# A change to a kernel

A Trainium2 kernel in raw Bass. Each change is traced through the code before it is run; then its result is given, and at the end why.

## The inputs

From the reference program:

~~~python
D_MODEL = 1024
BATCH = 1
SEQ = 1024
DEPTH = 2
CHUNK = 64
EPS = 1e-6
CONV_WIDTH = 3
CONV_DIM = D_MODEL // 2
RET_HEADS = 4
RET_HEAD_DIM = (D_MODEL // 2) // RET_HEADS
RET_DIM = RET_HEADS * RET_HEAD_DIM
ROPE_THETA = 10000.0
SB_HEADS = 8
SB_HEAD_DIM = D_MODEL // SB_HEADS
SB_DIM = SB_HEADS * SB_HEAD_DIM
SB_BLOCK = 128
FFN_MULT_OF = 256
D_FF = -(-8 * D_MODEL // (3 * FFN_MULT_OF)) * FFN_MULT_OF
EVEN_IN = 3 * CONV_DIM + 4 * RET_DIM
N_EVEN = (DEPTH + 1) // 2
N_ODD = DEPTH // 2
kernel_name = 'hybrid_conv_retention_stickbreaking_adaln_trunk'
_drawn_inputs = setup_inputs
def setup_inputs(seed: int = 0) -> dict:
    key = jax.random.key(seed)
    ks = jax.random.split(key, 17)
    def nrm(k, shape, fan_in, mult=1.0):
        return jax.random.normal(k, shape, jnp.float32) * (mult * fan_in ** -0.5)
    def gain(k, shape):
        return 1.0 + 0.02 * jax.random.normal(k, shape, jnp.float32)
    return {
        'x': jax.random.normal(ks[0], (BATCH, SEQ, D_MODEL), jnp.float32),
        'c': jax.random.normal(ks[1], (BATCH, D_MODEL), jnp.float32),
        'ada_w': nrm(ks[2], (DEPTH, D_MODEL, 6 * D_MODEL), D_MODEL, 0.5),
        'ada_b': 0.02 * jax.random.normal(ks[3], (DEPTH, 6 * D_MODEL), jnp.float32),
        'norm_mix_g': gain(ks[4], (DEPTH, D_MODEL)),
        'norm_ffn_g': gain(ks[5], (DEPTH, D_MODEL)),
        'ev_w_in': nrm(ks[6], (N_EVEN, D_MODEL, EVEN_IN), D_MODEL),
        'ev_conv_w': nrm(ks[7], (N_EVEN, CONV_WIDTH, CONV_DIM), CONV_WIDTH),
        'ev_ret_norm_g': gain(ks[8], (N_EVEN, RET_DIM)),
        'ev_w_out': nrm(ks[9], (N_EVEN, CONV_DIM + RET_DIM, D_MODEL), CONV_DIM + RET_DIM),
        'od_w_qkv': nrm(ks[10], (N_ODD, D_MODEL, 3 * SB_DIM), D_MODEL),
        'od_q_norm_g': gain(ks[11], (N_ODD, SB_HEAD_DIM)),
        'od_k_norm_g': gain(ks[12], (N_ODD, SB_HEAD_DIM)),
        'od_w_out': nrm(ks[13], (N_ODD, SB_DIM, D_MODEL), SB_DIM),
        'ffn_w_gate': nrm(ks[14], (DEPTH, D_MODEL, D_FF), D_MODEL),
        'ffn_w_up': nrm(ks[15], (DEPTH, D_MODEL, D_FF), D_MODEL),
        'ffn_w_down': nrm(ks[16], (DEPTH, D_FF, D_MODEL), D_FF),
    }
def setup_inputs(seed=0):
    import zlib
    import numpy as np
    out = dict(_drawn_inputs(seed))
    spreads = {}
    factors = {'norm_mix_g': 4.834,
     'norm_ffn_g': 25.08,
     'ev_ret_norm_g': 64.0,
     'od_q_norm_g': 200.0,
     'od_k_norm_g': 200.0,
     'od_w_qkv': 4.283,
     'od_w_out': 4.28}
    for name, (base, spread) in spreads.items():
        noise = np.random.default_rng([zlib.crc32(name.encode()), seed]).standard_normal(out[name].shape)
        drawn = base * np.exp(spread * noise) if base else spread * noise
        out[name] = __import__('jax').numpy.asarray(drawn.astype(out[name].dtype))
    for name, factor in factors.items():
        out[name] = (out[name] * factor).astype(out[name].dtype)
    return out
~~~

## The kernel

This version passes the check below. Parts that the changes do not touch are left out, as marked.

~~~python
from contextlib import ExitStack
import concourse.bass as bass
from concourse import mybir
F32 = mybir.dt.float32
F32R = mybir.dt.float32r
ALU = mybir.AluOpType
ACT = mybir.ActivationFunctionType
P = 128
T = 1024
D = 1024
KT = D // P
H = 512
# ... lines 13 to 21 left out
EPS = 1e-6
HEAD = 128
# ... lines 24 to 67 left out
RET_MISC = [("v", 0)]
for _u in range(UNITS):
    if _u % 2 == 0:
        RET_MISC += [("k", _u), ("s", _u)]
    if _u + 1 < UNITS:
        RET_MISC += [("v", _u + 1)]
    RET_MISC += [("stat", _u), ("ada", _u)]
# ... lines 75 to 81 left out
PHASES = [
    ("start", 1, dict(step=8, misc=2)),
    ("norm0", 1, dict(misc=2)),
    ("conv", 2, dict(slab=6, step=12, misc=1, ada=4)),
    ("ret", 1, dict(slab=16, step=32, misc=len(RET_MISC), ada=32)),
    ("out0", 1, dict(slab=8, step=16)),
    ("norm1", 1, dict(misc=2)),
    ("ffa0", 1, dict()),
    ("ffb0", 1, dict(slab=22, step=112, misc=10, ada=40)),
    ("norm2", 1, dict(misc=2)),
    ("qkv0", 1, dict(slab=3, step=6, misc=6)),
    ("heads", 3, dict(slab=6, step=12, misc=12)),
    ("head6", 1, dict(slab=3, step=6, misc=6)),
    ("head7", 1, dict()),
    ("out1", 1, dict(slab=8, step=16)),
    ("norm3", 1, dict(misc=2)),
# ... lines 98 to 114 left out
    def at(self, kind, phase, i, k):
        static = self.base[phase].get(kind, 0) + k
        return static, static + i * self.per[phase].get(kind, 0)
def build(nc, a):
# ... lines 119 to 121 left out
    with ExitStack() as ctx:
        sem = lambda name: ctx.enter_context(nc.semaphore(name))
        base = (nc.sbuf_base + 63) // 64 * 64
        KB = 1024
        def at(name, off, shape, dt=F32):
            return nc.alloc_sbuf_tensor_at(name, [P] + shape, dt, offset=base + off)
        XO, HO, WO, RO, QO, CO = 0, 32 * KB, 96 * KB, 144 * KB, 152 * KB, 200 * KB
        xT = at("xT", XO, [KT, T])
# ... lines 130 to 136 left out
        ident, ones_mean, ones_head = consts[:, 0, :], consts[:, 3, :], consts[:, 4, :]
        split_c = at("split_c", CO + 3584, [4, P], F32R)
# ... lines 139 to 160 left out
        f_y_ = at("f_y", XO, [4, T])
        f_sil_ = at("f_sil", XO + 16 * KB, [4, T])
        f_hid_ = at("f_hid", XO, [2, T])
        f_stg_ = at("f_stg", XO + 8 * KB, [2, 2, T], F32R)
# ... lines 165 to 168 left out
        f_first = at("f_first", XO + 16 * KB, [4, T])
# ... lines 170 to 173 left out
        ada_raw = [at(f"ada_raw{n}", QO + (37 + 4 * n) * KB, [KT // ADA_PIECES, ADA_COLS]) for n in range(2)]
        ada_acc = at("ada_acc", QO + 45 * KB, [4, P])
        csb = [at(f"csb{n}", QO + 2 * KB * n, [H]) for n in range(2)]
        zb = at("zb", QO + 4 * KB, [2 + T])
        yb = [at(f"yb{n}", QO + 8 * KB + 64 + 2 * KB * n, [H]) for n in range(2)]
        ob = [at(f"ob{n}", QO + 12 * KB + 64 + 2 * KB * n, [H]) for n in range(2)]
        ob_sp = [[at(f"ob_hi{n}", QO + 16 * KB + 64 + 2 * KB * n, [H], F32R),
                  at(f"ob_lo{n}", QO + 20 * KB + 64 + 2 * KB * n, [H], F32R)] for n in range(2)]
        r_q = [[at(f"r_q{p}{n}", QO + (4 * p + 2 * n) * KB, [H], F32R) for n in range(2)] for p in range(2)]
        r_k = [[at(f"r_k{p}{n}", QO + (8 + 4 * p + 2 * n) * KB, [H], F32R) for n in range(2)] for p in range(2)]
        r_v = [[at(f"r_v{p}{n}", QO + (16 + 4 * p + 2 * n) * KB, [RT, P], F32R) for n in range(2)] for p in range(2)]
        r_kn = [at(f"r_kn{n}", QO + (24 + 2 * n) * KB, [RT, P], F32R) for n in range(2)]
        r_qd = [at(f"r_qd{n}", QO + (28 + 2 * n) * KB, [H], F32R) for n in range(2)]
        q_dec = at("q_dec", QO + 32 * KB, [H])
        r_ol = at("r_ol", QO + 34 * KB, [H], F32R)
        r_s = [at(f"r_s{n}", QO + 36 * KB + 512 * n, [P], F32R) for n in range(2)]
        trig = at("trig", XO, [2, T])
        r_t = at("r_t", XO + 8 * KB, [H])
        r_u = at("r_u", XO + 10 * KB, [H])
        r_vsb = at("r_vsb", XO + 12 * KB, [H])
        decay = at("decay", XO + 16 * KB, [H + 4])
        k_dec = at("k_dec", XO + 18 * KB + 64, [RT])
        sg = [at(f"sg{p}", XO + (20 + 2 * p) * KB, [H]) for p in range(2)]
# ... lines 197 to 202 stand in the diff
        r_oh = at("r_oh", WO + 46 * KB, [H], F32R)
        s_qk = [[[at(f"s_{n}{p}{s}", QO + (24 * p + 8 * m + 4 * s) * KB, [T], F32R)
                  for s in range(2)] for m, n in enumerate("qk")] for p in range(2)]
        s_v = [[at(f"s_v{p}{s}", QO + (24 * p + 16 + 4 * s) * KB, [KT, P], F32R)
                for s in range(2)] for p in range(2)]
        s_z = at("s_z", XO, [2, H])
        s_s32 = at("s_s32", XO + 4 * KB, [H])
        s_w32 = at("s_w32", XO + 6 * KB, [2, H])
        s_e = [at(f"s_e{n}", (XO + 10 * KB, WO + 46 * KB)[n], [H]) for n in range(2)]
        s_s = at("s_s", XO + 12 * KB, [SRING, 2, H], F32R)
        s_w = at("s_w", XO + 24 * KB, [2, 2, H], F32R)
        s_raw = [at("s_raw", WO + 32 * KB, [H]), at("s_raw1", WO + 8 * KB, [H])]
        s_sq = [at("s_sq", WO + 34 * KB, [H]), at("s_sq1", WO + 10 * KB, [H])]
        s_r = [at("s_r", WO + 36 * KB, [H]), at("s_r1", WO + 12 * KB, [H])]
        s_t = at("s_t", WO + 38 * KB, [H])
        s_vsb = at("s_vsb", WO + 40 * KB, [H])
        s_osb = at("s_osb", WO + 42 * KB, [2, H])
        s_osp = [[at(f"s_osp{h}{q}", WO + (8 + 4 * h + 2 * q) * KB, [H], F32R) for q in range(2)] for h in range(NH)]
        w_sp3 = at("w_split3", QO + 8 * KB, [2, 2, D], F32R)
        ada_first = [at(f"ada_first{n}", (WO + 16 * KB, HO + 48 * KB, HO + 32 * KB, WO + 32 * KB)[n], [KT, 4 * P]) for n in range(FIRST_ADA)]
        first_acc = [ada_acc, at("ada_acc1", QO + 20 * KB, [4, P])]
        x_junk = at("x_junk", QO, [D])
        x_col = [at(f"x_col{n}", QO + 22 * KB + 64 * n, [KT]) for n in range(4)]
# ... lines 226 to 229 left out
        psM = ctx.enter_context(nc.psum_tensor("psM", [P, H], F32))
# ... lines 231 to 260 left out
        misc_read = sem("misc_read")
# ... lines 262 to 276 left out
        o_split_hi = sem("o_split_hi")
        o_split_part = sem("o_split_part")
        o_split_lo = sem("o_split_lo")
        o_last = sem("o_last")
        out_done = sem("out_done")
        tap = sem("tap")
        ob_hi = sem("ob_hi")
        ob_lo = sem("ob_lo")
        conv_stored = [sem(f"conv_stored{n}") for n in range(2)]
        trig_in = sem("trig_in")
        decay_in = sem("decay_in")
        k_dec_done = sem("k_dec_done")
        rot = sem("rot")
        qk_hi = sem("qk_hi")
        qk_lo = sem("qk_lo")
        qd_mul = sem("qd_mul")
        qd_hi = sem("qd_hi")
        qd_lo = sem("qd_lo")
        kn_hi = sem("kn_hi")
        kn_lo = sem("kn_lo")
        rs_hi = sem("rs_hi")
        r_vhi = sem("r_vhi")
        r_z = sem("r_z")
# ... lines 300 to 305 stand in the diff
        r_olo = sem("r_olo")
        ret_stored = [sem(f"ret_stored{n}") for n in range(2)]
        m_back = [sem(f"m_back{n}") for n in range(NH)]
        fx_out = sem("fx_out")
        fx_back = [sem(f"fx_back{h}") for h in range(NH)]
        fn_ht = sem("fn_ht")
        fn_hi = sem("fn_hi")
        fb_ready = sem("fb_ready")
        fb22_ready = sem("fb22_ready")
        ft_sum = sem("ft_sum")
        ft_hi = sem("ft_hi")
        ft_ready = {n: sem(f"ft{n}_ready") for n in ("t1", "t2", "t3", "t4")}
        fr_in = [sem(f"fr_in{n}") for n in range(4)]
        fw_sum = sem("fw_sum")
        fw_hi = sem("fw_hi")
        fw_ready = sem("fw_ready")
        fp_done = sem("fp_done")
        fe_p1 = sem("fe_p1")
        fe_sil = sem("fe_sil")
        fe_y1 = sem("fe_y1")
        fe_y2 = sem("fe_y2")
        fe_t22 = sem("fe_t22")
        fe_t12 = sem("fe_t12")
# ... lines 329 to 358 left out
        def step_psum(phase, s):
            return psM[:] if (phase, s) == ("out1", 2) else psG[:, bank(phase, s)]
# ... lines 361 to 365 left out
        def M(phase, i, k):
            return C.at("misc", phase, i, k)[1] + 1
        def norm_misc(norm, h):
            return M(norm, 0, h)
        def RM(kind, u):
            return M("ret", 0, RET_MISC.index((kind, u)))
# ... lines 372 to 379 left out
        def slab_src(phase, i, s):
            if phase == "conv":
                return cols(ev_in, ((1, 2, 0)[s % 3] * CONV + (s // 3) * P) + i * (2 * P))
            if phase == "ret":
                return cols(ev_in, 3 * CONV + (2, 0, 1, 3)[s % 4] * RET_HEADS * HEAD + (s // 4) * P)
# ... lines 385 to 392 left out
            return cols(od_in, (s % 3) * SB_HEADS * HEAD + (first + s // 3) * HEAD + i * (2 * HEAD))
        STREAM = [(n, it, per["slab"]) for n, it, per in PHASES if per.get("slab")]
        WINDOW = {"conv": (6,) * 6, "ret": (6,) * 4 + (4,) * 12, "out0": (4, 4, 4, 4, 5, 6, 7, 8), "ffb0": (6,) * 22,
# ... lines 396 to 398 left out
        def SLOT(phase, s):
# ... lines 400 to 403 left out
            if phase == "ret":
# ... lines 405 to 419 left out
        ADA_AFTER = {"conv": {0: (0,), 1: (1,), 3: (2,), 4: (3,)},
                     "ret": {1: (0, 1), 5: (2, 3), 6: (4,), 7: (5,), 8: (6,), 9: (7, 8, 9, 10, 11), 10: (12,), 11: (13,),
# ... lines 422 to 447 left out
        def out_freed(eng, l, slot):
            phase = f"out{l}"
            eng.wait_ge(gemm_done, G(phase, 0, 8 + OUT_SLOTS[phase].index(slot)))
        def f_at(name):
            return 2 * TURN.index(name)
# ... lines 453 to 462 left out
        def source_wait(eng, l, i, b):
# ... lines 464 to 468 left out
            if name in SUM_OF:
                eng.wait_ge(fw_sum, 8 * f_later(l, i) + SUMS.index((SUM_OF[name], m)) + 1)
# ... lines 471 to 482 left out
        def ada_cols_of(phase, i, g):
            first_group, per = {"conv": (4, 1), "ret": (6, 0), "ffb0": (14, 0)}[phase]
# ... lines 485 to 491 left out
        end_banks = [psZ[:, 0], psZ[:, 1], psO[:], psM[:]]
# ... lines 493 to 500 left out
        def _(sp):
            def ada(phase, i, k):
# ... lines 503 to 507 left out
                l = c // MOD if phase == "ret" else 0
# ... lines 509 to 604 left out
            for phase, iters, P_ in STREAM:
# ... lines 606 to 612 left out
                def body(i):
                    for s in range(P_):
# ... lines 615 to 620 left out
                        for k in ADA_AFTER.get(phase, {}).get(s, ()):
                            ada("ret" if phase == "out0" else phase, i, k)
# ... lines 623 to 637 left out
        def _(pool):
            pool.sem_inc(slab_ready, RAW)
            def o_split(hd, h):
# ... lines 641 to 651 left out
                for q, part in enumerate(parts):
                    pool.wait_ge(o_split_hi, 2 * n + q + 1)
                    got = nc.gpsimd.tensor_tensor(lo[:, part], s_osb[:, h, part], hi[:, part].bitcast(F32), ALU.subtract)
                    got.then_inc((o_last if final else o_split_lo) if q else o_split_part, 1)
            for phase, iters, P_ in STREAM:
                def body(i):
                    for s in range(P_):
# ... lines 659 to 695 left out
                        for q in range(QUARTERS):
                            part = slice(q * D // QUARTERS, (q + 1) * D // QUARTERS)
                            pool.wait_ge(hi_done, QUARTERS * n + (q + 1))
                            lo = nc.gpsimd.tensor_tensor(slot[:, 1, part], raw[:, part], slot[:, 0, part].bitcast(F32), ALU.subtract)
# ... lines 700 to 710 left out
        def _(pe):
# ... lines 712 to 721 left out
            def misc(phase, i, k, mms):
                pe.wait_ge(misc_read, M(phase, i, k) - 1)
                for mm in mms:
                    got = mm()
                got.then_inc(misc_done, 1)
# ... lines 727 to 752 left out
            def ada_group(phase, i):
                def one(g, mk):
                    pieces = C.at("ada", phase, i, ADA_PIECES * (g + 1))[1]
                    pe.wait_ge(ada_step, ADA_FREE + 2 * pieces)
                    misc(phase, i, mk, [lambda k=k: nc.tensor.matmul(
                        psM[:, k:k + 1], ada_acc[:, k], consts[:, 5, 0:1], start=True, stop=True)
                        for k in range(4)])
                return one
            def norm_pe(norm, h):
                g = 2 * int(norm[-1]) + h
                pe.wait_ge(n_add, KT * (g + 1))
                misc(norm, 0, norm_misc(norm, h) - norm_misc(norm, 0), [lambda: nc.tensor.matmul(psM[:], ones_mean, n_sum[:], start=True, stop=True)])
            pe.wait_ge(const_in, 16 * 9)
            misc("start", 0, 0, [lambda: nc.tensor.transpose(psM[:, 0:P], vecA_raw[:], ident)])
            misc("start", 0, 1, [lambda: nc.tensor.transpose(psM[:, 0:26], vecB_raw[0:26, :], consts[0:26, 0, 0:26])])
# ... lines 768 to 772 left out
            def first_cols(n, q):
                pe.wait_ge(ada_first_sum, min(KT * (2 * n + q + 1), FIRST_SUMS))
                for k in range(4):
                    mm = nc.tensor.matmul(psM[:, 4 * n + 8 * q + k:4 * n + 8 * q + k + 1], first_acc[q][:, k], consts[:, 5, 0:1], start=True, stop=True)
                if q:
                    mm.then_inc(misc_done, 1)
            def first_direct():
                pe.wait_ge(ada_first_in[7], 16)
                for k in range(4):
                    for kt in range(4, KT):
                        nc.tensor.matmul(psM[:, 16 + k:17 + k], ada_first[3][:, kt, P * k:P * k + P], c_act[:, kt:kt + 1],
# ... lines 784 to 790 left out
            pe.wait_ge(misc_read, M("norm0", 0, 0) - 1)
# ... lines 792 to 794 left out
            def first_conv():
# ... lines 796 to 818 left out
                pe.wait_ge(misc_read, M("norm0", 0, 1) - 1)
# ... lines 820 to 839 left out
            def ret_piece(u, kind, part):
                i, h = divmod(u, NH)
                s = 4 * u + kind
                proj("ret", 0, s, 4 * i + kind, h, hT, part=part)
                if part == 1 and h == 1:
                    used("ret", 0, s)
            def v_turn(u):
                bank_wait(pe, "ret", 0, 4 * u)
                misc("ret", 0, RET_MISC.index(("v", u)), [lambda j=j: nc.tensor.transpose(
                    psM[:, P * j:P * j + P], r_vsb[:, P * j:P * j + P], ident) for j in range(RT)])
            def k_turn(u):
                pe.wait_ge(rot, 6 * u + 6)
                misc("ret", 0, RET_MISC.index(("k", u)), [lambda j=j: nc.tensor.transpose(
                    psM[:, H - P - P * j:H - P * j], r_t[:, P * j:P * j + P], ident) for j in range(RT)])
            def state(u):
                pe.wait_ge(kn_lo, u // 2 + 1)
                pe.wait_ge(misc_read, RM("v", u))
                misc("ret", 0, RET_MISC.index(("s", u)), [lambda j=j: three(
                    psM[:, 0:P], [q[:, RT - 1 - j, :] for q in r_kn], [q[:, j, :] for q in r_v[u % 2]], j == 0, j == RT - 1)
                    for j in range(RT)])
            def scores(u, t):
                n = RT * u + t
                if t == 0:
                    pe.wait_ge(qk_lo, 2 * u + 2)
                three(psZ[:, n % 2, P * t:], [q[:, P * t:P * t + P] for q in r_k[u % 2]],
                      [q[:, P * t:] for q in r_q[u % 2]], True, True).then_inc(r_z, 1)
            def o_free(u):
                if u:
                    pe.wait_ge(r_ocp, 2 * u - 1)
            def inter(u):
                pe.wait_ge(qd_lo, u // 2 + 1)
                pe.wait_ge(misc_read, RM("s", u - 1))
                o_free(u)
                three(psO[:], [q[:] for q in r_s], [q[:] for q in r_qd], True, False, skip_group_check=True)
            def pv(u, t):
                n = RT * u + t
                pe.wait_ge(r_wst, ONE + 3 * n + 3)
                if t == 0:
                    pe.wait_ge(misc_read, RM("v", u))
                    if u % 2 == 0:
                        o_free(u)
                wt = r_wp[:, n % RPAR]
# ... lines 882 to 890 stand in the diff
                        if k == 0:
                            pe.wait_ge(m_back[h], 32)
                        if k == KT - 1:
                            pe.wait_ge(r_olo, UNITS - 1 + h)
                    else:
                        if k == 0:
                            pe.wait_ge(o_back[h], 32)
                        if k == KT - 1:
                            pe.wait_ge(o_last, h + 1)
                proj(phase, 0, 8 * h + m, m, h, hT, part=part, ready=ready if m == 0 else None, only=only)
            def ret_fill(u, n):
                if u + 1 < UNITS:
                    ret_piece(u + 1, n // 2, n % 2)
                else:
                    out_piece("out0", 0, n // 2, n % 2)
            def ret_phase(u):
                ret_piece(u, 3, 0)
                ret_piece(u, 3, 1)
                scores(u, 0)
                scores(u, 1)
                if u % 2 == 0:
                    k_turn(u)
                ret_fill(u, 0)
                if u % 2:
                    inter(u)
                pv(u, 0)
                scores(u, 2)
                ret_fill(u, 1)
                pv(u, 1)
                scores(u, 3)
                ret_fill(u, 2)
                if u % 2 == 0:
                    state(u)
                pv(u, 2)
                ret_fill(u, 3)
                if u + 1 < UNITS:
# ... lines 927 to 934 stand in the diff
            ret_piece(0, 1, 0)
            ret_piece(0, 1, 1)
            v_turn(0)
            ret_piece(0, 2, 0)
            ret_piece(0, 2, 1)
            for u in range(UNITS):
                ret_phase(u)
            def out_proj(phase, norm, begun=0):
                for h in range(NH):
                    for m in range(KT):
                        if h == 0 and m < begun:
                            continue
                        out_piece(phase, h, m)
                        if h == 1:
                            used(phase, 0, 8 + m, m == KT - 1)
                            if m == STAT:
                                norm_pe(norm, 0)
            def out_turn(e):
                t, k4 = END[e]
                if e >= 4:
                    pe.wait_ge(end_read[e % 4], e // 4)
                for j in range(4):
                    mm = nc.tensor.transpose(end_banks[e % 4][:, P * j:P * j + P], xT[:, 4 * k4 + j, P * t:P * t + P], ident)
                mm.then_inc(end_done, 1)
            def gate_up(l):
# ... lines 960 to 964 left out
                first_banks = [psG[:, 0], psG[:, 1], psG[:, 2], psG[:, 3], psZ[:, 0], psZ[:, 1], psO[:], psM[:]]
# ... lines 966 to 982 left out
                def first_bank_free(e, m):
                    if e < 2:
                        bank_wait(pe, out_phase, 0, 12 + 2 * e + m)
                    elif e == 3:
                        if m:
                            pe.wait_ge(misc_read, norm_misc(norm, 1))
                        elif l == 0:
                            pe.wait_ge(r_ocp, 2 * UNITS)
# ... lines 991 to 1024 left out
            def down(phase, next_norm=None):
# ... lines 1026 to 1030 left out
                for j, pairs in enumerate(DOWN_TURNS):
                    for turn_pass in range(2):
                        h = down_half(j, turn_pass)
                        for m in range(KT):
# ... lines 1035 to 1040 left out
                            for x, pair in enumerate(pairs):
                                slab = DOWN_SLABS.index((pair, m // 4))
# ... lines 1043 to 1053 left out
                            if phase == "ffb0" and s in ADA_COLS_AT:
                                ada_group(phase, 0)(ADA_COLS_AT.index(s), ADA_COLS_AT.index(s))
# ... lines 1056 to 1073 left out
            def qkv_misc(phase, i, off, e, head):
                hd = head[0] + i * head[1]
                s, h, n = qkv_step(phase, e)
                if s < 2:
                    pe.wait_ge(s_raw_cp, 4 * hd + (n + 1))
                    sq = s_sq[qk_pair(phase, n)]
                    misc(phase, i, 2 * off + e, [lambda: nc.tensor.matmul(psM[:], ones_head, sq[:], start=True, stop=True)])
                else:
                    bank_wait(pe, phase, i, 2 * off + e)
                    misc(phase, i, 2 * off + e, [lambda j=j: nc.tensor.transpose(psM[:, P * j:P * j + P], s_vsb[:, P * j:P * j + P], ident)
                                                 for j in range(4)])
            def z_tile(par, hd, t):
# ... lines 1086 to 1096 left out
                if diag:
                    mm = nc.tensor.matmul(zb_[:, c0:c0 + P], split_c[:, 0], split_c[:, 3], start=False, stop=True, skip_group_check=True)
                mm.then_inc(s_zd, 1)
            def cum_tile(hd, t):
# ... lines 1101 to 1103 left out
                for n in range(2):
                    mm = nc.tensor.matmul(zbank[t % ZRING][:, c0:], split_c[:, 1], s_s[:, t % SRING, n, c0:], start=False, stop=n == 1, skip_group_check=True)
                mm.then_inc(s_cum, 1)
            def run_tile(hd, t):
# ... lines 1108 to 1112 left out
                for n in range(2):
                    mm = nc.tensor.matmul(s_run[:, c0:], split_c[:, 2], s_s[:, t % SRING, n, c0:], start=j == 4 * h + 3 and n == 0, stop=n == 1, skip_group_check=True)
                mm.then_inc(s_ones, 1)
            def pv_tile(par, hd, t, wait_v=None):
# ... lines 1117 to 1119 left out
                if t == 0:
                    pe.wait_ge(misc_read, hd * 6 + (C.base["qkv0"]["misc"] + 6))
# ... lines 1122 to 1142 left out
            def head(phase, i, off, hd, hd_next, par):
# ... lines 1144 to 1146 left out
                def stat(t):
                    if t in DONE:
                        qkv_misc(phase, i, off, DONE[t], hd_next)
                for t in range(1, NT):
                    slot(hd, par, t, True, lambda: fill(t), lambda: stat(t))
                slot(hd + 1, 1 - par, 0, False, misc_step=lambda: stat(NT), before=hd)
# ... lines 1153 to 1164 left out
            for k in range(KT):
                first_qkv((3, 4), k)
                if k in (1, 3, 6):
                    first_misc((1, 3, 6).index(k))
# ... lines 1169 to 1199 left out
        def _(act):
# ... lines 1201 to 1215 left out
            def fn(o, i_, f, **kw):
                return nc.scalar.activation(o, i_, f, **kw)
            def load_set(n):
                nc.scalar.add_instruction(mybir.InstLoadActFuncSet(name=nc.get_next_instruction_name(), act_func_set_id=n))
            def norm_hi(norm, h, k):
# ... lines 1221 to 1223 left out
                if which:
                    act.wait_ge(fn_ht, 16 * l + KT * h + k + 1)
                    fn(hT[0][:, h, k], xT[:, k, half(h)], ACT.Identity, bias=sh).then_inc(fn_hi, 1)
                    return
                act.wait_ge(n_ht, e + 1)
                fn(hT[0][:, h, k], n_t[k % 2][:], ACT.Identity, bias=sh).then_inc(n_hi, 1)
            def norm_squares(norm, h, x_wait, tiles_after=lambda m: ()):
                g = 2 * int(norm[-1]) + h
                for k in range(KT):
# ... lines 1233 to 1235 left out
                    fn(n_sq[k % 2][:], xT[:, k, half(h)], ACT.Square).then_inc(n_sqd, 1)
                    for tile in tiles_after(k):
                        norm_hi(norm, 0, tile)
            def norm_root(norm, h):
# ... lines 1240 to 1244 left out
                fn(n_r[:], psM[:], ACT.Ln, bias=EPS).then_inc(n_rs, 1)
                act.wait_ge(n_rs, 2 * g + 1)
                fn(n_r[:], n_r[:], ACT.Exp, scale=-0.5).then_inc(n_rs, 1)
# ... lines 1248 to 1257 left out
            fn(vecA[:], psM[:, 0:P], ACT.Copy).then_inc(misc_read, 1)
            act.wait_ge(misc_done, 2)
            fn(vecB[:], psM[:, 0:26], ACT.Copy).then_inc(misc_read, 1)
            act.wait_ge(misc_read, 2)
            fn(c_e[:], vecB[:, B_C:B_C + KT], ACT.Exp, scale=-1.0).then_inc(c_steps, 1)
            def x_squares(h):
                act.wait_ge(x_nat_in[h], 16)
                for n in range(4 * h, 4 * h + 4):
                    if n:
                        act.wait_ge(x_sq, n)
                    fn(x_junk[:], x_nat[:, n], ACT.Square, accum_out=x_col[0][:, n:n + 1]).then_inc(x_sq, 1)
            def x_column_root(h):
                c = slice(4 * h, 4 * h + 4)
                act.wait_ge(x_sq, 4 * h + 4)
                fn(x_col[1][:, c], x_col[0][:, c], ACT.Ln, scale=1.0 / D, bias=EPS).then_inc(x_rs, 1)
                act.wait_ge(x_rs, 2 * h + 1)
                fn(x_col[1][:, c], x_col[1][:, c], ACT.Exp, scale=-0.5).then_inc(x_rs, 1)
            def x_diagonal(h):
                act.wait_ge(x_newt, 5 * h + 5)
                for j in range(4):
                    fn(x_diag[h][:, j], ident, ACT.Copy, scale=x_col[1][:, 4 * h + j:4 * h + j + 1]).then_inc(x_dg, 1)
# ... lines 1279 to 1330 left out
            def v_copy(u):
                act.wait_ge(gemm_done, G("ret", 0, 4 * u))
                fn(r_vsb[:], psG[:, bank("ret", 4 * u)], ACT.Copy).then_inc(bank_read[bank("ret", 4 * u)], 1)
            def v_high(u):
# ... lines 1335 to 1337 left out
                fn(r_v[u % 2][0][:], psM[:].rearrange("p (j c) -> p j c", c=P), ACT.Copy).then_inc(r_vhi, 1)
            def gate_silu(u):
                act.wait_ge(gemm_done, G("ret", 0, 4 * u + 3))
                fn(sg[u % 2][:], psG[:, bank("ret", 4 * u + 3)], ACT.Silu).then_inc(bank_read[bank("ret", 4 * u + 3)], 1)
# ... lines 1342 to 1363 left out
            def ret_phase(u):
# ... lines 1365 to 1368 left out
                if u + 1 == UNITS:
                    act.wait_ge(qk_lo, 2 * UNITS)
                    x_reload(0)
                load_set(SILU_SET)
                gate_silu(u)
                if u >= UNITS - 2:
                    m_reload(h)
                load_set(LN_EXP_SET)
                if h == 0:
                    act.wait_ge(misc_read, RM("k", u))
                    fn(r_kn[0][:], r_u[:].rearrange("p (j c) -> p j c", c=P), ACT.Copy).then_inc(kn_hi, 1)
                if 0 < u < UNITS - 1:
                    out_low_store(u - 1)
                if u + 1 < UNITS:
                    v_copy(u + 1)
                if h == 0:
                    act.wait_ge(misc_done, RM("s", u))
                    fn(r_s[0][:], psM[:, 0:P], ACT.Copy).then_inc(rs_hi, 1)
                if u + 1 < UNITS:
                    v_high(u + 1)
                act.wait_ge(r_pv, RT * u + RT)
                if u:
                    act.wait_ge(r_on, 2 * u - 1)
# ... lines 1392 to 1401 stand in the diff
                    act.wait_ge(qd_mul, i + 1)
                    fn(r_qd[0][:], r_u[:], ACT.Copy).then_inc(qd_hi, 1)
                elif i + 1 < RET_HEADS:
                    act.wait_ge(r_wst, ONE + 3 * RT * (u + 1))
                    decays(i + 1)
            v_copy(0)
            qk_high(0, 0)
            for h in range(NH):
                act.wait_ge(conv_stored[h], 32 * 4)
            v_high(0)
            for u in range(UNITS):
                ret_phase(u)
            out_high(UNITS - 1)
            act.wait_ge(r_olo, UNITS)
            x_reload(4)
            def gate_up(l, x_wait):
                norm = f"norm{2 * l + 1}"
                def x_spill(h, ks):
                    act.dma_start(x_dram.rearrange("k p t -> p k t")[:, ks, half(h)], xT[:, ks, half(h)]).then_inc(fx_out, 16)
                def w_high(loc):
                    i, b = f_place(loc)
                    if i >= PAIRS:
                        return
                    source_wait(act, l, i, b)
# ... lines 1426 to 1554 left out
            def qkv_first(phase, i, off, e, head):
# ... lines 1556 to 1559 left out
                if m < 2:
# ... lines 1561 to 1568 left out
                    fn(sq[:], raw[:], ACT.Square).then_inc(s_raw_cp, 1)
# ... lines 1570 to 1575 left out
            def qkv_second(phase, i, off, e, par, head):
# ... lines 1577 to 1579 left out
                if m < 2:
                    root = s_r[qk_pair(phase, n)]
                    fn(root[:], psM[:], ACT.Ln, bias=EPS).then_inc(misc_read, 1)
                    act.wait_ge(misc_read, M(phase, i, 2 * off + e))
                    fn(root[:], root[:], ACT.Exp, scale=-0.5).then_inc(s_rs, 1)
                else:
                    fn(s_v[par][0][:, 4 * h:4 * h + 4, :], psM[:].rearrange("p (j c) -> p j c", c=P), ACT.Copy).then_inc(s_vhi, 1)
            def soft(hd, t):
# ... lines 1588 to 1595 left out
                fn(buf, buf, ACT.Exp, scale=-1.0).then_inc(s_act, 1)
                act.wait_ge(s_act, nt * 3 + 2)
                fn(buf, buf, ACT.Ln, bias=1.0).then_inc(s_act, 1)
            def weights(hd, t):
# ... lines 1600 to 1603 left out
                if t in LATER:
# ... lines 1605 to 1607 left out
                    fn(s_e[LATER.index(t) % 2][:, c1:], s_run[:, c1:], ACT.Exp).then_inc(s_er, 1)
# ... lines 1609 to 1681 left out
        def _(dve):
# ... lines 1683 to 1689 left out
            def split(o, i_, hi_sem, hi_n, lo_sem, add=None):
                V.tensor_copy(o[0], i_).then_inc(hi_sem, 1)
                dve.wait_ge(hi_sem, hi_n)
                V.tensor_tensor(o[1], i_, o[0].bitcast(F32), ALU.subtract).then_inc(lo_sem, 1)
# ... lines 1694 to 1705 left out
            def ada_cols(phase, i, mk, c):
                dve.wait_ge(misc_done, M(phase, i, mk))
                at_ = bass.ds(c, 4)
                V.tensor_tensor(mod[:, at_], psM[:, 0:4], vecA[:, at_], ALU.add).then_inc(misc_read, 1)
# ... lines 1710 to 1714 left out
            class Norm:
# ... lines 1716 to 1725 left out
                def newton(self, h):
# ... lines 1727 to 1729 left out
                    V.scalar_tensor_tensor(nt[:], psM[:], EPS, n_r[:], ALU.add, ALU.mult).then_inc(misc_read, 1)
                    dve.wait_ge(misc_read, norm_misc(self.norm, h))
# ... lines 1732 to 1735 left out
                def low(self, h, k):
# ... lines 1737 to 1740 left out
                    if which:
                        dve.wait_ge(fn_hi, 16 * l + KT * h + k + 1)
                        V.scalar_tensor_tensor(lo, xT[:, k, half(h)], sh, hi.bitcast(F32), ALU.add, ALU.subtract).then_inc(fb22_ready if h else fb_ready, 1)
                        return
                    dve.wait_ge(n_hi, e + 1)
                    V.scalar_tensor_tensor(lo, n_t[k % 2][:], sh, hi.bitcast(F32), ALU.add, ALU.subtract).then_inc(h_ready, 1)
# ... lines 1747 to 1775 left out
            V.tensor_copy(split_c[:, 0:3], consts[:, 0:3]).then_inc(c_split, 1)
            V.tensor_copy(split_c[:, 3], consts[:, 6]).then_inc(c_split, 1)
# ... lines 1778 to 1784 left out
            V.tensor_scalar(qg[:, 0:1], vecB[:, B_Q:B_Q + 1], HEAD ** -0.5, None, ALU.mult).then_inc(c_steps, 1)
# ... lines 1786 to 1801 left out
            def x_newton(h):
# ... lines 1803 to 1805 left out
                V.tensor_scalar(v, x_col[0][:, c], 1.0 / D, EPS, ALU.mult, ALU.add).then_inc(x_newt, 1)
# ... lines 1807 to 1814 left out
            def first_mod(n):
                c = 4 * n
                dve.wait_ge(misc_done, M("norm0", 0, n))
                V.tensor_tensor(mod[:, KT + c:KT + c + 4], psM[:, 8 + c:12 + c], vecA[:, KT + c:KT + c + 4], ALU.add).then_inc(first_scale, 1)
                dve.wait_ge(first_scale, n + 1)
                if n:
                    scale = mod[:, KT + c:KT + c + 4]
                    V.tensor_tensor(scale, psM[:, 16:20], scale, ALU.add).then_inc(first_scale, 1)
                    dve.wait_ge(first_scale, 3)
                V.tensor_tensor(mod[:, c:c + 4], psM[:, c:c + 4], vecA[:, c:c + 4], ALU.add).then_inc(misc_read, 1)
# ... lines 1825 to 1827 left out
                dve.wait_ge(misc_read, M("norm0", 0, n))
# ... lines 1829 to 1899 left out
            def rotate(u, m):
                h, r = u % 2, 2 * u + m
                b = bank("ret", 4 * u + 1 + m)
                ps, cs, sn = psG[:, b], trig[:, 0, half(h)], trig[:, 1, half(h)]
                dve.wait_ge(gemm_done, G("ret", 0, 4 * u + 1 + m))
# ... lines 1905 to 1913 left out
                bank_wait(dve, "ret", 0, 4 * u + 1 + m)
                V.tensor_tensor(r_t[:], r_t[:], r_u[:], ALU.add).then_inc(rot, 1)
            def qk_low(u, m):
# ... lines 1917 to 1919 left out
                V.tensor_tensor(lo[:], r_t[:], hi[:].bitcast(F32), ALU.subtract).then_inc(qk_lo, 1)
# ... lines 1921 to 1923 left out
            def q_decayed_low(u):
                dve.wait_ge(qd_hi, u // 2 + 1)
                V.tensor_tensor(r_qd[1][:], r_u[:], r_qd[0][:].bitcast(F32), ALU.subtract).then_inc(qd_lo, 1)
            def k_decayed(u):
                dve.wait_ge(k_dec_done, u // 2 + 1)
                dve.wait_ge(misc_done, RM("k", u))
                V.tensor_tensor(r_u[:].rearrange("p (j c) -> p j c", c=P), psM[:].rearrange("p (j c) -> p j c", c=P),
                                k_dec[:].unsqueeze(2).to_broadcast((P, RT, P)), ALU.mult).then_inc(misc_read, 1)
            def k_decayed_low(u):
                dve.wait_ge(kn_hi, u // 2 + 1)
                V.tensor_tensor(r_kn[1][:], r_u[:].rearrange("p (j c) -> p j c", c=P), r_kn[0][:].bitcast(F32), ALU.subtract).then_inc(kn_lo, 1)
            def state_low(u):
                dve.wait_ge(rs_hi, u // 2 + 1)
                V.tensor_tensor(r_s[1][:], psM[:, 0:P], r_s[0][:].bitcast(F32), ALU.subtract).then_inc(misc_read, 1)
            def v_low(u):
                dve.wait_ge(r_vhi, u + 1)
                V.tensor_tensor(r_v[u % 2][1][:], psM[:].rearrange("p (j c) -> p j c", c=P), r_v[u % 2][0][:].bitcast(F32), ALU.subtract).then_inc(misc_read, 1)
            def weight(u, t):
                n = RT * u + t
                dve.wait_ge(r_z, n + 1)
                dve.wait_ge(r_wst, ONE + 3 * n)
                V.tensor_tensor(r_w32[:, P * t:], psZ[:, n % 2, P * t:], decay[:, 0:H - P * t], ALU.mult).then_inc(r_wst, 1)
                dve.wait_ge(r_wst, ONE + 3 * n + 1)
                if n >= RPAR:
                    dve.wait_ge(r_pv, n - RPAR + 1)
                split([r_wp[:, n % RPAR, q, P * t:] for q in range(2)], r_w32[:, P * t:], r_wst, ONE + 3 * n + 2, r_wst)
            def finish(u):
                i, h = divmod(u, NH)
                dve.wait_ge(r_rs, u + 1)
                dve.wait_ge(r_olo, u)
                V.scalar_tensor_tensor(r_o32[:], r_osb[:], vecB[:, B_RET + i:B_RET + i + 1], r_r[:], ALU.mult, ALU.mult).then_inc(r_on, 1)
                dve.wait_ge(r_on, 2 * u + 1)
                bank_wait(dve, "ret", 0, 4 * u + 3)
                V.tensor_tensor(r_o32[:], r_o32[:], sg[h][:], ALU.mult).then_inc(r_on, 1)
            def out_low(u):
                i, h = divmod(u, NH)
                dve.wait_ge(r_ohi, u + 1)
                if u < UNITS - 2:
                    if u:
                        dve.wait_ge(ret_stored[1 - h], 32 * ((u + 1) // 2))
                    hi, lo = r_oh[:], r_ol[:]
# ... lines 1965 to 1970 stand in the diff
                if h == 0:
                    dve.wait_ge(decay_in, 32 * (i + 1))
                    V.tensor_scalar(k_dec[:], decay[:, P:H + 1:P], HEAD ** 0.5, None, ALU.mult).then_inc(k_dec_done, 1)
                qk_low(u, 1)
                if u:
                    finish(u - 1)
                ada("ret", 0, 4 * u)
                weight(u, 0)
                if u:
                    out_low(u - 1)
                if h == 0:
                    k_decayed(u)
                weight(u, 1)
                if h == 0:
                    k_decayed_low(u)
                weight(u, 2)
                ada("ret", 0, 4 * u + 1)
                weight(u, 3)
                if h == 0:
                    state_low(u)
                ada("ret", 0, 4 * u + 2)
                if u + 1 < UNITS:
                    v_low(u + 1)
# ... lines 1994 to 1999 stand in the diff
                    if h == 0:
                        q_decayed_low(u + 1)
                ada_cols("ret", 0, RET_MISC.index(("ada", u)), ada_cols_of("ret", 0, u))
            rotate(0, 0)
            v_low(0)
            qk_low(0, 0)
            for u in range(UNITS - 1):
                ret_phase(u)
            def out_step(phase, s):
                l = int(phase[-1])
                h, m = divmod(s, KT)
                b = bank(phase, s)
                if s in (0, 4):
                    dve.wait_ge(x_back[s // 4], 16 * (l + 1))
                g1 = l * MOD + 2 * KT + m
                dve.wait_ge(gemm_done, G(phase, 0, s))
                V.scalar_tensor_tensor(xT[:, m, half(h)], step_psum(phase, s), mod[:, g1:g1 + 1], xT[:, m, half(h)], ALU.mult, ALU.add).then_inc(bank_read[b], 1)
            def w_low(l, loc):
                i, b = f_place(loc)
                if i >= PAIRS:
                    return
                slot, src = f_w[:, loc % WRING], f_source(i, b)
                dve.wait_ge(fw_hi, LAYER_BLOCKS * l + loc + 1)
                V.tensor_tensor(slot[:, 1], src, slot[:, 0].bitcast(F32), ALU.subtract).then_inc(fw_ready, 1)
            def w_sum(l, i, n):
# ... lines 2025 to 2032 left out
                elif name == "s3":
                    dve.wait_ge(fr_in[m], 16 * (g + 1))
                    sum_ = V.tensor_tensor(a21, a21, a11, ALU.subtract)
                elif name == "s2":
                    dve.wait_ge(fw_sum, before + SUMS.index(("s1", m)) + 1)
                    dve.wait_ge(fw_ready, f_block(l, i, m) + 1)
                    sum_ = V.tensor_tensor(a11, s1, a11, ALU.subtract)
                else:
                    dve.wait_ge(fw_sum, before + SUMS.index(("s2", m)) + 1)
                    dve.wait_ge(fw_ready, f_block(l, i, 2 + m) + 1)
                    sum_ = V.tensor_tensor(a12, a12, a11, ALU.subtract)
                sum_.then_inc(fw_sum, 1)
            def out_dve(phase, norm, begun=0):
# ... lines 2046 to 2060 left out
                def t_sum(name, k):
                    if name == "t1":
                        dve.wait_ge(fb22_ready, KT * l + k + 1)
                        sum_ = V.tensor_tensor(n12[k], n12[k], n11[k], ALU.subtract)
                    elif name == "t2":
                        dve.wait_ge(ft_sum, 16 * l + k + 1)
                        sum_ = V.scalar_tensor_tensor(f_t2[:, k], n22[k], sh[4 + k], n12[k], ALU.add, ALU.subtract)
                    elif name == "t3":
                        dve.wait_ge(ft_sum, 16 * l + 4 + k + 1)
                        sum_ = V.scalar_tensor_tensor(n11[k], n11[k], sh[k], f_t2[:, k], ALU.add, ALU.subtract)
                    else:
                        sum_ = V.scalar_tensor_tensor(n21[k], n21[k], sh[4 + k], f_t2[:, k], ALU.add, ALU.subtract)
                    sum_.then_inc(ft_sum, 1)
                def t_low(name, k):
# ... lines 2075 to 2079 left out
                    V.tensor_tensor(lo, src, hi.bitcast(F32), ALU.subtract).then_inc(ft_ready[name], 1)
                def first_hidden(e):
# ... lines 2082 to 2086 left out
                    V.tensor_tensor(first_hid, first_sil, (psG[:, 1], psG[:, 3], psZ[:, 1], psM[:])[e], ALU.mult).then_inc(fe_hid, 1)
                def first_low(e):
                    dve.wait_ge(fe_hi, 4 * f_turn(l, 0) + e + 1)
                    V.tensor_tensor(first_stg[:, 1], first_hid, first_stg[:, 0].bitcast(F32), ALU.subtract).then_inc(fe_lo, 1)
# ... lines 2091 to 2140 left out
            def gate_up_dve(l):
# ... lines 2142 to 2151 left out
                def hid_low(i, e):
                    dve.wait_ge(fe_hi, 4 * f_turn(l, i) + e + 1)
                    V.tensor_tensor(f_stg[e % 2][1], f_hid[e % 2], f_stg[e % 2][0].bitcast(F32), ALU.subtract).then_inc(fe_lo, 1)
# ... lines 2155 to 2195 left out
            def down_dve(phase, norm=None, gains=None):
                l = int(phase[-1])
                for j in range(len(DOWN_TURNS)):
                    final = j == len(DOWN_TURNS) - 1
                    for turn_pass in range(2):
# ... lines 2201 to 2206 left out
                        for m in range(KT):
# ... lines 2208 to 2214 left out
                            if norm and s in ADA_COLS_AT:
                                group = ADA_COLS_AT.index(s)
                                ada_cols(phase, 0, group, ada_cols_of(phase, 0, group))
                            if norm and s in ADA_AT:
                                ada(phase, 0, ADA_AT.index(s))
# ... lines 2220 to 2224 left out
                                        norm.add(0, KT - 2)
                                        norm.add(0, KT - 1)
                                    if m == 1:
                                        gains()
                                        norm.newton(0)
                                    for k in FINAL_TILES.get(m, ()):
                                        norm.h_tile(0, k)
                        if norm and final and h == 1:
                            norm.add(h, KT - 2)
                            norm.add(h, KT - 1)
                            norm.h_tile(0, KT - 1)
                            dve.wait_ge(h_ready, KT * norm.q + KT - 1)
                            norm.newton(1)
            u = UNITS - 1
            rotate(u, 1)
            qk_low(u, 1)
            finish(u - 1)
            ada("ret", 0, 4 * u)
            weight(u, 0)
            out_low(u - 1)
            weight(u, 1)
            ada("ret", 0, 4 * u + 1)
            weight(u, 2)
# ... lines 2248 to 2253 stand in the diff
            out_low(u)
            ada_cols("ret", 0, RET_MISC.index(("ada", u)), ada_cols_of("ret", 0, u))
            dve.wait_ge(misc_read, C.base["norm1"]["misc"])
            mod_gain(0, 1, 3)
            out_dve("out0", Norm("norm1"), 2)
            def gains():
                dve.wait_ge(misc_read, C.base["norm2"]["misc"])
                mod_gain(1, 0, 4)
                mod_gain(1, 1, 5)
            gate_up_dve(0)
            norm2 = Norm("norm2")
            down_dve("ffb0", norm2, gains)
            def qkv_dve(phase, i, off, e, par, head):
                hd = head[0] + i * head[1]
                m, h, n = qkv_step(phase, e)
                if m < 2:
                    n0 = hd * 12 + 3 * n
                    dve.wait_ge(s_rs, hd * 4 + (n + 1))
                    dve.wait_ge(s_qk3, n0)
                    gain = qg[:, 0:1] if m == 0 else vecB[:, B_K:B_K + 1]
                    pair = qk_pair(phase, n)
                    V.scalar_tensor_tensor(s_t[:], s_raw[pair][:], gain, s_r[pair][:], ALU.mult, ALU.mult).then_inc(s_qk3, 1)
                    dve.wait_ge(s_qk3, n0 + 1)
                    split([q[:, half(h)] for q in s_qk[par][m]], s_t[:], s_qk3, n0 + 2, s_qk3)
                else:
                    dve.wait_ge(s_vhi, hd * 2 + (h + 1))
                    vv = slice(4 * h, 4 * h + 4)
                    V.tensor_tensor(s_v[par][1][:, vv], psM[:].rearrange("p (j c) -> p j c", c=P), s_v[par][0][:, vv].bitcast(F32), ALU.subtract).then_inc(misc_read, 1)
            def softplus(hd, t):
# ... lines 2283 to 2297 left out
                V.tensor_tensor(s_s[:, t % SRING, 1, c0:], s_s32[:, c0:], s_s[:, t % SRING, 0, c0:].bitcast(F32), ALU.subtract).then_inc(s_sp, 1)
            def wsplit(hd, t):
# ... lines 2300 to 2304 left out
                if t in LATER:
# ... lines 2306 to 2308 left out
                    V.tensor_tensor(w32, w32, s_e[LATER.index(t) % 2][:, c1:], ALU.mult).then_inc(s_wm, 1)
# ... lines 2310 to 2356 left out
def shape_constants():
# ... lines 2358 to 2365 left out
    consts[:, 4] = 1 / HEAD
    consts[:, 5] = 1
    consts[:, 6] = np.where(i[:, None] >= i[None, :], f(-1e30), f(0))
    inv = f(1) / (f(10000.0) ** (np.arange(0, HEAD, 2, dtype=f) / f(HEAD)))
# ... lines 2370 to 2375 left out
    decay = np.where(seen, np.exp(np.abs(u - j) * log_g[:, None, None]), 0) * HEAD ** -0.5
# ... lines 2377 to 2389 left out
~~~

## The check

Each version is built for the chip and then run in the instruction-level simulator with its race detector on. The run must end, and the outputs must be finite and agree with the reference within bounds. A version can fail by a data race, a semaphore race, a deadlock, NaN or inf, wrong values, a read of memory that it has not written, or a refusal by the build. The simulator fills memory that was never written with NaN and refuses most reads of bytes that still belong to an earlier tile. The race detector takes semaphore waits and drains, with what follows from them, as order. Queue order serves between TensorE's matmuls and transposes, except in the row-tile case below; on another engine it does not order a compute instruction's write after an earlier compute instruction's read, whatever the distance. It also counts as data races, when nothing orders them, two engines on one PSUM bank and 32-partition quadrant, reads included; two matmuls from different row tiles of one tiling mode into one bank and quadrant; and two Pool instructions in which different Q7 cores both read or both write the same 16 partitions, the cores being counted from each operand's start partition. A wait on an engine's compute instruction covers its earlier compute instructions. Most reads of SBUF or PSUM bytes last written under another tensor's name are refused, padding included.

## Change 1, to the kernel above

~~~diff
--- before.py
+++ after.py
@@ -197,6 +197,8 @@
         r_w32 = at("r_w32", XO + 24 * KB, [H])
         r_osb = at("r_osb", XO + 26 * KB, [H])
         r_osq = at("r_osq", XO + 28 * KB, [H])
+        r_osql = at("r_osql", XO + 28 * KB, [H], F32R)
+        r_osqh = at("r_osqh", XO + 24 * KB, [H], F32R)
         r_r = at("r_r", XO + 30 * KB, [H])
         r_wp = at("r_wp", WO + 32 * KB, [RPAR, 2, H], F32R)
         r_o32 = at("r_o32", WO + 44 * KB, [H])
@@ -300,6 +302,8 @@
         r_wst = sem("r_wst")
         r_pv = sem("r_pv")
         r_ocp = sem("r_ocp")
+        r_osqh_in = sem("r_osqh_in")
+        r_osql_in = sem("r_osql_in")
         r_rs = sem("r_rs")
         r_on = sem("r_on")
         r_ohi = sem("r_ohi")
@@ -882,9 +886,10 @@
                 three(psO[:, P * t:], [q[:, t, :] for q in r_v[u % 2]], [wt[:, q, P * t:] for q in range(2)],
                       t == 0 and u % 2 == 0, t == RT - 1, skip_group_check=True).then_inc(r_pv, 1)
             def ret_stat(u):
-                pe.wait_ge(r_ocp, 2 * u + 2)
-                misc("ret", 0, RET_MISC.index(("stat", u)), [lambda: nc.tensor.matmul(
-                    psM[:], ones_head, r_osq[:], start=True, stop=True)])
+                pe.wait_ge(r_osql_in, u + 1)
+                misc("ret", 0, RET_MISC.index(("stat", u)), [
+                    lambda: nc.tensor.matmul(psM[:], split_c[:, 2], r_osqh[:], start=True, stop=False),
+                    lambda: nc.tensor.matmul(psM[:], split_c[:, 2], r_osql[:], start=False, stop=True)])
             def out_piece(phase, h, m, part=None, only=None):
                 def ready(k):
                     if phase == "out0":
@@ -927,8 +932,8 @@
                     v_turn(u + 1)
                 pv(u, 3)
                 ret_fill(u, 4)
+                ret_fill(u, 5)
                 ret_stat(u)
-                ret_fill(u, 5)
                 ada_group("ret", 0)(u, RET_MISC.index(("ada", u)))
             ret_piece(0, 0, 0)
             ret_piece(0, 0, 1)
@@ -1392,10 +1397,11 @@
                 fn(r_osb[:], psO[:], ACT.Copy).then_inc(r_ocp, 1)
                 act.wait_ge(r_ocp, 2 * u + 1)
                 fn(r_osq[:], r_osb[:], ACT.Square).then_inc(r_ocp, 1)
+                fn(r_osqh[:], r_osb[:], ACT.Square).then_inc(r_osqh_in, 1)
                 if u + 1 < UNITS:
                     qk_high(u + 1, 0)
                 act.wait_ge(misc_done, RM("stat", u))
-                fn(r_r[:], psM[:], ACT.Ln, bias=EPS).then_inc(misc_read, 1)
+                fn(r_r[:], psM[:], ACT.Ln, scale=-1.0 / HEAD, bias=EPS).then_inc(misc_read, 1)
                 act.wait_ge(misc_read, RM("stat", u))
                 fn(r_r[:], r_r[:], ACT.Exp, scale=-0.5).then_inc(r_rs, 1)
                 if h == 0:
@@ -1965,6 +1971,9 @@
                 else:
                     hi, lo = hT[0][:, h, KT - 1], hT[1][:, h, KT - 1]
                 V.tensor_tensor(lo, r_o32[:], hi.bitcast(F32), ALU.subtract).then_inc(r_olo, 1)
+            def square_low(u):
+                dve.wait_ge(r_osqh_in, u + 1)
+                V.tensor_tensor(r_osql[:], r_osq[:], r_osqh[:].bitcast(F32), ALU.subtract).then_inc(r_osql_in, 1)
             def ret_phase(u):
                 i, h = divmod(u, NH)
                 rotate(u, 1)
@@ -1994,6 +2003,7 @@
                     rotate(u + 1, 0)
                     if h == 0:
                         q_decayed(u + 1)
+                square_low(u)
                 ada("ret", 0, 4 * u + 3)
                 if u + 1 < UNITS:
                     qk_low(u + 1, 0)
@@ -2248,6 +2258,7 @@
             ada("ret", 0, 4 * u + 2)
             weight(u, 3)
             ada("ret", 0, 4 * u + 3)
+            square_low(u)
             out_step("out0", 0)
             out_step("out0", 1)
             finish(u)
~~~

### Trace

1. Hunks in order.
 - Buffers: `r_osql` (F32R) at XO+28 KB, the bytes of `r_osq`; `r_osqh` (F32R) at XO+24 KB, the bytes of `r_w32`. Each is 512×4 = 2 KB.
 - Semaphores `r_osqh_in` and `r_osql_in`.
 - PE `ret_stat`: waits on `r_osql_in` instead of `r_ocp`; two F32R matmuls with `split_c[:, 2]` into psM instead of one with `ones_head`.
 - PE `ret_phase`: `ret_fill(u, 5)` goes ahead of `ret_stat(u)`.
 - ACT: a second Square into `r_osqh`; Ln gets `scale=-1.0 / HEAD`.
 - DVE: new `square_low`, called in `ret_phase` and in the written-out last unit.

2. Does ACT's write of `r_osqh` hit `r_w32` while DVE still reads it? For u=0, `weight(0,3)` has n=3 and its low half raises `r_wst` to ONE+12. `pv(0,3)` waits for `ONE + 3 * n + 3`, the same value, then increments `r_pv` to 4. ACT waits `act.wait_ge(r_pv, RT * u + RT)`, which is 4, before its copy and both squares. The wait on the low subtraction also covers the earlier DVE copy and multiply. For u=1 the numbers are ONE+24 and 8. The chain closes the question.

3. The other direction: `weight(u+1,0)` writes `r_w32` over `r_osqh`, which `square_low(u)` and the first stat matmul read. DVE queue order alone does not order that write after the reads. `weight` first waits `dve.wait_ge(r_z, n + 1)`, which for u=0 is r_z ≥ 5. That increment is on `scores(1,0)`, which PE issues in `ret_phase(1)`, after `ret_stat(0)`; MATMULs start and complete in program order, as the Trainium skill's TensorE page states. `ret_stat(0)` itself waited on `r_osql_in` ≥ 1, so DVE's own read is ordered too. The last unit has no later `weight`.

4. `square_low` waits only on `r_osqh_in`, yet reads `r_osq`. ACT issues the `r_osq` Square before the `r_osqh` Square, and a wait on an ACT compute instruction covers its earlier compute instructions. Both operands are therefore visible. The subtraction is in place: output and first input have equal addresses, equal 4-byte elements and step 1, so no shifted overlap arises. `tensor_tensor` has no 2-port mode, so no second half runs ahead.

5. Names. `r_osq` is wholly rewritten by ACT as `r_osq` each unit before `square_low` reads it; the bytes then become `r_osql`, which PE reads under that name. `r_osqh` is wholly written by ACT and read as `r_osqh` by DVE and PE. `weight(u+1,t)` reads only the `P * t:` columns of `r_w32` that it has just written. No stale-name read appears.

6. ACT overwriting `r_osq`, `r_osqh` and `r_osb` in unit u+1: ACT has passed `act.wait_ge(misc_done, RM("stat", u))`, which follows both stat matmuls, which follow `square_low(u)`, which follows the second Square's read of `r_osb`. That also covers ACT's write after its own read. `finish` still guards `r_osb` through `r_on`.

7. `split_c` in the retention phase: is it written by then? DVE's `V.tensor_copy(split_c[:, 0:3], consts[:, 0:3])` is issued long before `square_low`, and the wait on `r_osql_in` covers it. At CO+3584 it lies outside the XO, WO and QO buffers shown. Both matmul operands are F32R, 128×128 and 128×512, one PSUM bank out.

8. Value of `split_c[:, 2]`. The fill of `consts[:, 2]` is left out. `run_tile` multiplies the split softplus by this matrix and ACT applies `ACT.Exp` to `s_run` without a scale to decay weights, which fits a matrix of −1. Then the psM sum is −Σx² and `scale=-1.0 / HEAD` makes it +mean, so Ln sees mean+EPS as before. The high part plus the remainder keeps the precision, and −1 is exact.

9. PSUM group. `misc` issues start=True, stop=False, then start=False, stop=True back to back, and increments on the second. Nothing else writes psM between. ACT reads after `misc_done`.

10. Deadlock, middle unit. DVE reaches `square_low(u)` after `rotate(u+1,0)`, whose GEMM ends in `ret_fill(u,3)`, ahead of `pv(u,3)`. `pv(u,3)` needs `weight(u,3)`, already issued. ACT's `r_on` ≥ 2u−1 comes from `finish(u-1)`, earlier on DVE. PE's fills 4 and 5 are kind 2 of unit u+1; the bank is taken at part 0, which already preceded `ret_stat`, so moving part 1 forward adds no bank dependency. PE then waits for `square_low`, which waits on nothing behind it. After it, `qk_low(u+1,0)` needs `qk_high(u+1,0)`, placed on ACT before the stat wait, and `q_decayed_low` needs ACT past the stat, which DVE has already released. `ada(…, 4u+3)` precedes `ada_cols`, and `ada_group` follows `ret_stat`, so no loop forms.

11. Last unit. Fills 4 and 5 are `out_piece("out0", 0, 2, ·)`; `ready if m == 0` means no `r_olo` wait there. `square_low` sits before `out_step("out0", 0)` and waits on `r_pv` only through ACT. ACT's `x_reload(4)` overwrites XO+16 KB upward after `act.wait_ge(r_olo, UNITS)`; by then `misc_done` for the stat and `finish` have passed, so the new buffers are dead.

12. The removed wait `r_ocp, 2 * u + 2`: `o_free` keeps its own `2 * u - 1`, and `first_bank_free` keeps `2 * UNITS`. The second Square does not touch `r_ocp`, so its counts hold. Each new semaphore has one incrementer and counts once per unit. The total number of semaphores cannot be formed from the visible lines.

13. Weighing: no fault found. The riskiest access is the `r_osqh` alias on `r_w32`, closed by `dve.wait_ge(r_z, n + 1)` one way and `act.wait_ge(r_pv, RT * u + RT)` the other. What remains is the unseen value of `consts[:, 2]`. The forecast is a pass.

Verdict before the run: it passes the check (chance of passing: 88 in 100).

### Result

The version passed the check. It also gave the right result on a Trainium2 chip.

## Why change 1 passed

A near version failed with a data race:

~~~text
RaceCondition: Single-core race (core 0)
WRITE(r_osqh_153) without proper synchronization with prior op WRITE(xT_49) that updates x_back0 to 16, but this WRITE only waited on x_back0 >= 0. The prior op is SDMA packets on HWDGE queue of Activation (qActDynamicHW) engines 0,1,2,3,4,5,6,7,8,9,10,11,12,13,14,15 (#49 on engine 0).
Prior Instruction I-15202 : ACT DMACopy wait:S[qk_lo]>=16 out=[dt.float32@xT_49_set:[[8192, 128], [1024, 4], [1, 1024]]] in=[dt.float32@x_spill_set:[[1024, 128], [131072, 4], [1, 1024]]] queue=qActDynamicHW mode=Copy oob_is_err=True cce_op=AluOpType.bypass single_packet=False ant_dge_precooked=True  update:S[x_back0]+=16
[cut]
~~~

From that version to this one:

~~~diff
--- before.py
+++ after.py
@@ -199,5 +199,5 @@
         r_osq = at("r_osq", XO + 28 * KB, [H])
         r_osql = at("r_osql", XO + 28 * KB, [H], F32R)
-        r_osqh = at("r_osqh", XO + 14 * KB, [H], F32R)
+        r_osqh = at("r_osqh", XO + 24 * KB, [H], F32R)
         r_r = at("r_r", XO + 30 * KB, [H])
         r_wp = at("r_wp", WO + 32 * KB, [RPAR, 2, H], F32R)
~~~

The easiest place to break is where the square's high part lives. In the last unit ACT issues `x_reload(0)` after `act.wait_ge(qk_lo, 2 * UNITS)`, before that unit's `psO` copy and squares. The message shows this DMA: it waits for `qk_lo` at 16, writes `[1024, 4], [1, 1024]` of `xT`, so 4 × 1024 × 4 bytes = 16 KB per partition, and updates `x_back0`. With argument 0 it most likely fills XO to XO+16 KB.

The near version put `r_osqh` at XO+14 KB, inside that range, and nothing made ACT's write wait for the DMA. The message names that pair: `WRITE(r_osqh_153)` against `WRITE(xT_49)`, with only `x_back0 >= 0` waited on.

The line `r_osqh = at("r_osqh", XO + 24 * KB, [H], F32R)` moves it to XO+24 to XO+26 KB, within the second half of `xT`. That half comes back through `x_reload(4)`, after `act.wait_ge(r_olo, UNITS)`: `out_low` of the last unit follows `finish`, hence `r_rs`, hence both stat matmuls. The bytes shared with `r_w32` are ordered by the `r_pv` wait on ACT and the `r_z` wait in `weight`.

The deciding rule comes from the message: ACT queue order does not order its write after its own DMA.

The trace in hindsight. The forecast was right. Steps 2 and 3 decide the `r_w32` alias; step 11 closes `x_reload(4)`. The gap is in step 11: it never tests `x_reload(0)`, already issued when ACT squares in the last unit, and step 13 names the `r_w32` alias as the riskiest access. The near run shows the offset against that DMA mattered as much.

Left-out lines: step 8 infers −1 in `consts[:, 2]` from `run_tile`; step 10's bank taken at part 0 rests on `proj`; step 11's range rests on `x_reload`. The result settles the sign and scale in step 8, the absence of deadlock, and the semaphore total left open in step 12.

To carry over. When a new scratch buffer is laid over a tensor that DMAs refill in pieces, compute each refill's byte range and issue point, and check that the buffer's last use is ordered before the refill of its bytes; the issuing engine's queue order does not order its later write after the DMA.
